# A change to a kernel

A Trainium2 kernel in raw Bass. Each change is traced through the code before it is run; then its result is given, and at the end why.

## The inputs

From the reference program:

~~~python
D_MODEL = 1024
BATCH = 1
SEQ = 256
DEPTH = 2
HEAD_DIM = 64
GROUP_WIDTH = D_MODEL // 2
GROUP_HEADS = GROUP_WIDTH // HEAD_DIM
RW_HEADS = GROUP_HEADS
RW_DIM = GROUP_WIDTH
DECAY_LORA = 64
AAA_LORA = 64
GATE_LORA = 128
RW_GN_EPS = 64e-5
MLA_HEADS = GROUP_HEADS
MLA_NOPE = HEAD_DIM
MLA_ROPE = HEAD_DIM // 2
MLA_V = HEAD_DIM
MLA_Q_RANK = D_MODEL // 4
MLA_KV_RANK = D_MODEL // 8
FOX_HEADS = GROUP_HEADS
FOX_DIM = GROUP_WIDTH
MOBA_HEADS = GROUP_HEADS
MOBA_DIM = GROUP_WIDTH
MOBA_BLOCK = 256
MOBA_TOPK = 3
MOBA_Q_CHUNK = 32
Q_BLOCK = 128
ROPE_THETA = 10000.0
NORM_EPS = 1e-6
D_FF = 256 * ((8 * D_MODEL // 3 + 255) // 256)
N_EXPERTS = 8
TOP_K = 2
D_EXPERT = 7 * D_MODEL // 2
RW_SIZES = (RW_DIM, RW_DIM, RW_DIM, DECAY_LORA, AAA_LORA, GATE_LORA)
RW_COLS = sum(RW_SIZES)
MLA_SIZES = (MLA_Q_RANK, MLA_KV_RANK, MLA_ROPE)
IN0_COLS = RW_COLS + sum(MLA_SIZES)
FOX_SIZES = (FOX_DIM, FOX_DIM, FOX_DIM, FOX_HEADS)
FOX_COLS = sum(FOX_SIZES)
D_MIX = D_MODEL
def setup_inputs(seed=0):
    out = dict(first_inputs(seed))
    for name, value in second_inputs(seed + 1).items():
        if name != "x":
            out[name + "_2"] = value
    return out
def setup_inputs(seed=0):
    import zlib
    import numpy as np
    out = dict(_drawn_inputs(seed))
    spreads = {}
    factors = {'rw_lnx_b_0': 2.743,
     'mla_qnorm_0': 2.702,
     'norm_gain_2': 4.323,
     'conv_b_2': 3.519,
     'gate_a_b_2': 35.868,
     'gate_x_b_2': 26.529}
    for name, (base, spread) in spreads.items():
        noise = np.random.default_rng([zlib.crc32(name.encode()), seed]).standard_normal(out[name].shape)
        drawn = base * np.exp(spread * noise) if base else spread * noise
        out[name] = __import__('jax').numpy.asarray(drawn.astype(out[name].dtype))
    for name, factor in factors.items():
        out[name] = (out[name] * factor).astype(out[name].dtype)
    return out
~~~

## The kernel

This version passes the check below. Parts that the changes do not touch are left out, as marked.

~~~python
from contextlib import ExitStack
import numpy as np
import concourse.bass as bass
from concourse import mybir
F32 = mybir.dt.float32
F32R = mybir.dt.float32r
BF16 = mybir.dt.bfloat16
I32 = mybir.dt.int32
ALU = mybir.AluOpType
ACT = mybir.ActivationFunctionType
AX_X = mybir.AxisListType.X
P = 128
T = 256
TT = T // P
D = 1024
DC = D // P
# ... lines 17 to 20 left out
E = 8
RING = 5
DEEP = 7
SLOT = 2048
# ... lines 25 to 29 left out
QN = 8 * MOE_STEPS
PAIRS = 3
N_EARLY = N_IN0 + N_OUT + N_FFN + N_IN1 + N_OUT
N_MOE = E * MOE_SLOTS
# ... lines 34 to 43 left out
def rope_table(n_rot, theta, period, first=0):
# ... lines 45 to 53 left out
def rope_partner(n_rot, period, first=0):
# ... lines 55 to 92 left out
    for name, rot, theta, period, first in (("mla", 32, 1e4, 128, 64), ("full", 64, 1e4, 64, 0), ("part", 16, 5e5, 64, 0)):
# ... lines 94 to 101 left out
def program(nc, x_dram, const_dram, param_dram, w_dram, out_dram, const_at):
    ctx = ExitStack()
    with ctx:
        def sb(name, cols, dt=F32):
            return ctx.enter_context(nc.sbuf_tensor(name, [P, cols], dt))
        def sem(name):
            return ctx.enter_context(nc.semaphore(name))
        with nc.sbuf_tensor("weight_ring", [P, DEEP * SLOT], F32) as ring:
            pass
        with ExitStack() as over:
            over.enter_context(nc.sbuf_tensor("ring_start", [P, 3 * SLOT], F32))
            scratch_b = over.enter_context(nc.sbuf_tensor("rwkv_scratch", [P, 7168], F32))
        with ExitStack() as over:
            pair_low = [over.enter_context(nc.sbuf_tensor(f"moe_pair_low{i}", [P, 2 * SLOT], F32R)) for i in range(PAIRS)]
# ... lines 116 to 118 left out
        with nc.sbuf_tensor("attention_qk", [P, 2 * NH * T], F32) as mla_qk:
# ... lines 120 to 123 left out
        with nc.sbuf_tensor("moe_down_high0", [P, SLOT], F32R) as down_high0:
            pass
        with nc.sbuf_tensor("late_y_low", [P, DC * T], F32R) as ylo_:
# ... lines 127 to 131 left out
        with nc.sbuf_tensor("late_y_high", [P, DC * T], F32R) as yhi_:
# ... lines 133 to 139 left out
        with ExitStack() as over:
            over.enter_context(nc.sbuf_tensor("parameters_start", [P, par_at["wa2"][0]], F32))
            late_high = [over.enter_context(nc.sbuf_tensor(f"late_high{i}", [P, SLOT], F32R)) for i in range(2)]
        with ExitStack() as over:
            over.enter_context(nc.sbuf_tensor("parameters_first", [P, par_at["wa2"][0]], F32))
            pair_high1 = over.enter_context(nc.sbuf_tensor("moe_pair_high1", [P, 2 * SLOT], F32R))
        assert par_at["wa2"][0] + 2 * SLOT <= par_at["foxbf"][0]
        par = sb("parameters", param_dram.shape[1])
        tiny = sb("tiny", 192)
        zero16 = sb("zero16", P, BF16)
        passes_i = sb("expert_passes", 1, I32)
        ARENA = 15872
        with nc.sbuf_tensor("arena", [P, ARENA], F32) as arena:
            pass
        with ExitStack() as over:
            over.enter_context(nc.sbuf_tensor("arena_start", [P, ARENA - 4 * SLOT - 4 * 512 - T], F32))
            ohT = over.enter_context(nc.sbuf_tensor("onehot_turned", [P, T], F32R))
            hhi = [over.enter_context(nc.sbuf_tensor(f"hidden_high{i}", [P, 512], F32R)) for i in range(2)]
            hlo = [over.enter_context(nc.sbuf_tensor(f"hidden_low{i}", [P, 512], F32R)) for i in range(2)]
            pair_high0 = over.enter_context(nc.sbuf_tensor("moe_pair_high0", [P, 2 * SLOT], F32R))
            down_high1 = over.enter_context(nc.sbuf_tensor("moe_down_high1", [P, SLOT], F32R))
            down_low.append(over.enter_context(nc.sbuf_tensor("moe_down_low1", [P, SLOT], F32R)))
        down_raw = [ring[:, 6 * SLOT:7 * SLOT], arena[:, ARENA - SLOT:ARENA]]
        pair_high, down_high = [pair_high0, pair_high1], [down_high0, down_high1]
# ... lines 164 to 171 left out
        uhi = uhi_[:, :].rearrange("p (c t) -> p c t", c=DC)
        ulo = ulo_[:, :].rearrange("p (c t) -> p c t", c=DC)
        u_parts, y_parts = (uhi, ulo), [x[:, :].rearrange("p (c t) -> p c t", c=DC) for x in (yhi_, ylo_)]
        xhi, xlo = [[x[:, i * D:(i + 1) * D].rearrange("p (c s) -> p c s", c=DC) for i in range(2)] for x in (uhi_, ulo_)]
# ... lines 176 to 183 left out
        def col(name, i):
            a, _ = par_at[name]
# ... lines 186 to 196 left out
        banks = [ctx.enter_context(nc.psum_tensor(f"bank{i}", [P, 512], F32)) for i in range(8)]
# ... lines 198 to 202 left out
        gate_landed, up_landed = [[sem(f"moe_{k}_landed{i}") for i in range(PAIRS)] for k in ("gate", "up")]
        down_landed = [sem(f"moe_down_landed{i}") for i in range(3)]
        late_landed = {i: sem(f"late_weights_landed{i}") for i in (4, 5, 6, 2, 3)}
        high = [sem("weights_high_ready"), sem("late_weights_high_ready")]
        split = [sem("weights_split"), sem("late_weights_split")]
        moe_high_ready, moe_split = sem("moe_weights_high_ready"), sem("moe_weights_split")
# ... lines 209 to 224 left out
        S = {n: sem(n) for n in names}
# ... lines 226 to 244 left out
        A = Channel((0, 1, 6, 7), sem("psum_for_scalar"), sem("scalar_read_psum"))
# ... lines 246 to 260 left out
            def say(self, ins, name):
                self.said[name] = self.said.get(name, 0) + 1
                ins.then_inc(S[name], 1)
# ... lines 264 to 300 left out
        Lg = [att.take(384) for _ in range(NL)]
        PTs = [att.take(384) for _ in range(4)]
        before = Arena(ARENA - (NL + 4) * 384)
        shifted = [before.take(2 * (T + 1)).rearrange("p (j t) -> p j t", j=2) for _ in range(2)]
        std_q, std_kv, kpe_sin, kpe_cos = [before.take(T) for _ in range(4)]
        inv0 = before.take(T)
        raw = [before.take(2 * T) for _ in range(2)]
# ... lines 308 to 340 left out
        fz, fe, fl, fd, fnd = [a1.take(T) for _ in range(5)]
# ... lines 342 to 347 left out
        rank, selm, ex, comb, posm = [am.take(TT * E) for _ in range(5)]
# ... lines 349 to 355 left out
        sigb = [am.take(2 * T) for _ in range(2)]
        hf = [am.take(2 * T) for _ in range(2)]
# ... lines 358 to 365 left out
        cq, ck = [chunks(ah.take(2 * T), 2) for _ in range(2)]
# ... lines 367 to 370 left out
        lr, li, lt = [chunks(ah.take(2 * T), 2) for _ in range(3)]
        la, lu, lq = lr, li, bx
        zl, zb = [ah.take(4 * 384).rearrange("p (h n) -> p h n", h=4) for _ in range(2)]
        zw = zb
        LOGITS = ah.at
        late_Lg = [ah.take(384) for _ in range(NH)]
# ... lines 377 to 396 left out
        def place(n, late=0):
# ... lines 398 to 400 left out
        moe_order = [("gate", 0), ("up", 0), ("gate", 1), ("up", 1)]
        for q in range(QN):
            moe_order += [("down", q - 1)] * (q >= 1) + [("gate", q + 2), ("up", q + 2)] * (q + 2 < QN)
        moe_order.append(("down", QN - 1))
        moe_at = {x: n for n, x in enumerate(moe_order)}
# ... lines 406 to 415 left out
        def moe_row(kind, q):
            e, j = divmod(q, MOE_STEPS)
            at = {"gate": max(3 * j - 1, 0), "up": max(3 * j, 1), "down": min(3 * j + 4, MOE_SLOTS - 1)}[kind]
            return W_MOE + e * MOE_SLOTS + at
        def moe_place(kind, q):
            if kind == "down" and q == QN - 1:
                return ring[:, 2 * SLOT:3 * SLOT], pair_low[1][:, 0:SLOT], pair_high[0][:, 0:SLOT]
            if kind == "down":
                return down_raw[q % 2], down_low[q % 2][:, :], down_high[q % 2][:, :]
            a = SLOT * (kind == "up")
            k = 2 * (q % PAIRS) * SLOT + a
            return ring[:, k:k + SLOT], pair_low[q % PAIRS][:, a:a + SLOT], pair_high[q % 2][:, a:a + SLOT]
        def moe_landing(kind, q):
            if kind == "down" and q == QN - 1:
                return down_landed[2], 1, 1
            if kind == "down":
                return down_landed[q % 2], q // 2 + 1, QN // 2 - q % 2
            k = q % PAIRS
            return (gate_landed if kind == "gate" else up_landed)[k], q // PAIRS + 1, len(range(k, QN, PAIRS))
        block = ctx.enter_context(nc.Block())
        @block.tensor
        def _(pe):
            wn = [0, 0]
            def mm(out, lhsT, rhs, start=True, stop=True):
                return pe.matmul(out, lhsT, rhs, start=start, stop=stop, skip_group_check=True)
            def mm3(out, lhs, rhs, start, stop):
                mm(out, lhs[0], rhs[0], start=start, stop=False)
                mm(out, lhs[0], rhs[1], start=False, stop=False)
                return mm(out, lhs[1], rhs[0], start=False, stop=stop)
            def tr(out, in_):
                return pe.transpose(out, in_, C("ident"))
            def parts(n, late, inner):
                pair = (high_buffer(n, late), split_ring[place(n, late)])
                return [x[:, :].rearrange("p (c n) -> p c n", c=inner) for x in pair]
            operand = {"pieces": 0, "first": {}}
            def operand_split(order=range(DC), pieces=2):
                for i in range(pieces):
                    operand["first"][order[i * DC // pieces]] = operand["pieces"] + i + 1
                operand["pieces"] += pieces
            def operand_piece(c):
                if c in operand["first"]:
# ... lines 457 to 482 stand in the diff
                for c in range(DC):
                    if c % 2 == 0:
                        pe.wait_ge(S["sq_piece"], piece + c // 2 + 1)
                    last = mm(bank[:, 0:T], C("ones"), src[:, c * T:(c + 1) * T], start=(c == 0), stop=(c == DC - 1))
                return last
            def sums_of_sums(bank, src, n, rest=()):
                pe.wait_ge(S["sq_sum"], n)
                chunks_ = (0, 1) + tuple(rest)
                for i, c in enumerate(chunks_):
                    if i == 2:
# ... lines 493 to 511 stand in the diff
                    if i < NH:
                        bank = V.claim(pe)
                        V.fill(scores(i, bank))
                    if between is not None:
# ... lines 516 to 555 left out
            project(V)
            project(V)
            project(V)
# ... lines 559 to 567 left out
            project(V)
            project(V)
            pe.wait_ge(S["kk_sq"], 1)
            head_sums([sq_[:, (GC + c) * T:(GC + c + 1) * T] for c in range(GC)])
            project(V)
# ... lines 573 to 579 left out
            project(V)
            project(V)
# ... lines 582 to 591 left out
            project(V)
# ... lines 593 to 667 left out
            for a in range(TT):
# ... lines 669 to 671 left out
                for n, m in enumerate(LEVELS):
# ... lines 673 to 747 left out
            def out_part(i, j, cs_, bank_ahead=None):
                n = first_out + i
                if bank_ahead is not None:
                    pe.wait_ge(split[0], n + 1)
# ... lines 752 to 755 left out
                cols = slice(j * P, (j + 1) * P)
# ... lines 757 to 779 left out
            def ffn_gu(k, step):
                for g in range(2):
                    n = k + g
                    pe.wait_ge(split[0], n + 1)
                    h, l = parts(n, 0, DC)
                    bank = banks[2 * g + step % 2]
                    if step == 0 and g == 0:
                        pe.wait_ge(A.freed, A.np)
                        mm(bank[:, :], zero16[:, :], zero16[:, 0:1].broadcast_to([P, 512]), stop=False)
                        for c in range(DC):
                            operand_piece(c)
                            for j in range(2):
                                cols = slice(j * P, (j + 1) * P)
# ... lines 793 to 797 left out
                        sums_of_sums(banks[3], squares_low, 3).then_inc(S["std_ready"], 1)
# ... lines 799 to 801 left out
                    for j in range(2):
                        cols = slice(j * P, (j + 1) * P)
# ... lines 804 to 809 left out
            def ffn_down(n, step):
                pe.wait_ge(S["ffn_hid"], step + 1)
                pe.wait_ge(split[0], n + 1)
                h, l = parts(n, 0, 2)
                hh, hl = chunks(hhi[step % 2][:, :], 2), chunks(hlo[step % 2][:, :], 2)
                for f in range(2):
                    for c in range(DC):
                        cols = slice(c * P, (c + 1) * P)
# ... lines 818 to 821 left out
            def ffn_last_down(n, step):
                pe.wait_ge(S["ffn_hid"], step + 1)
                pe.wait_ge(split[0], n + 1)
                h, l = parts(n, 0, 2)
                hh, hl = chunks(hhi[step % 2][:, :], 2), chunks(hlo[step % 2][:, :], 2)
                for c in range(DC):
                    cols = slice(c * P, (c + 1) * P)
# ... lines 829 to 876 left out
            def turned(n, ch=A):
                pe.wait_ge(S["prob_ready"], NH + n + 1)
                bank = ch.claim(pe)
                for lo in (0, P, 2 * P):
                    last = tr(bank[:, lo:lo + P], logits_of(NH + n)[:, lo:lo + P])
                turned_at[n] = (ch.freed, ch.fill(last))
# ... lines 883 to 900 left out
            project(V)
# ... lines 902 to 910 left out
            project(V)
# ... lines 912 to 917 left out
            project(V)
# ... lines 919 to 928 left out
            project(V)
# ... lines 930 to 935 left out
            project(V)
# ... lines 937 to 948 left out
            first_out = wn[0]
# ... lines 950 to 952 left out
            def out_begin(i, ch, ahead=0):
                pe.wait_ge(split[0], first_out + i + 1)
                bank = ch.claim(pe, ahead)[:, :]
                mm(bank, zero16[:, :], zero16[:, 0:1].broadcast_to([P, 512]), stop=False)
                out_banks[i] = bank.rearrange("p (j t) -> p j t", j=2)
            def out_part(i, cs_):
                h, l = parts(first_out + i, 0, DC)
                for c in cs_:
                    pe.wait_ge(S["act_lo"], y_piece + {0: 1, 1: 1, 2: 1, 3: 1, 4: 2, 5: 2, 6: 3, 7: 4}[c])
                    for j in range(2):
                        cols = slice(j * P, (j + 1) * P)
                        last = mm3(out_banks[i][:, j, :], (h[:, c, cols], l[:, c, cols]), (y_parts[0][:, c, :], y_parts[1][:, c, :]),
                                   False, c == DC - 1)
                return last
            def out_end(i, ch, last):
                consumed[0, first_out + i] = (ch.filled, ch.fill(last))
# ... lines 969 to 998 left out
            wn[0] += N_OUT
# ... lines 1000 to 1002 left out
            mm(bank[:, :], zero16[:, :], zero16[:, 0:1].broadcast_to([P, 512]), stop=False)
# ... lines 1004 to 1030 left out
            pe.wait_ge(A.freed, A.np)
            pe.wait_ge(V.freed, V.np)
            pe.wait_ge(flag_ready, 1)
            passes = pe.value_load(passes_i[0:1, 0:1], min_val=1, max_val=2)
            for name in ("moe_gu", "moe_down"):
                mm(banks[4][:, 0:P], zero16[:, :], zero16[:, :]).then_inc(S[name], QN)
            with pe.Fori(0, passes) as ps:
                ex0, steps0, slots0 = pe.snap(ps * E), pe.snap(ps * QN), pe.snap(ps * N_MOE)
                adds0 = pe.snap(ps * (4 * E))
                def gate_up(q):
# ... lines 1041 to 1051 stand in the diff
                    if q:
                        pe.wait_ge(S["moe_hid"], steps0 + q)
                    for f in range(2):
                        last = tr(banks[3][:, f * P:(f + 1) * P], hf[q % 2][:, f * P:(f + 1) * P])
                    last.then_inc(S["moe_tr"], 1)
# ... lines 1057 to 1073 stand in the diff
                    if e >= 2:
                        pe.wait_ge(S["moe_add"], adds0 + 4 * (e - 1))
                    for c4 in range(2):
                        for c in range(4):
                            for a in range(TT):
                                cc = 4 * c4 + c
                                last = mm(banks[6 + c4][:, c * P:(c + 1) * P], ttok[:, a, cc * P:(cc + 1) * P], oh[:, a, :],
                                          start=(a == 0), stop=(a == 1))
                    last.then_inc(S["moe_g"], 1)
                def turn_onehot(e):
                    if e:
                        pe.wait_ge(S["moe_add"], adds0 + 4 * e)
                    for a in range(TT):
                        tr(banks[2][:, a * P:(a + 1) * P], oh[:, a, :])
                    for a in range(TT):
                        last = mm(banks[2][:, T:T + 1], oh[:, a, :], cur[:, 2 + a:3 + a], start=(a == 0), stop=(a == TT - 1))
                    last.then_inc(S["moe_gt"], 1)
                def scatter(e, quarters):
                    pe.wait_ge(S["moe_ohT"], ex0 + (e + 1))
                    for c2 in quarters:
                        bank = banks[(2, 6, 7, 2)[c2]]
                        if c2 % 2 == 0:
                            pe.wait_ge(S["moe_ytok"], ex0 * 2 + (2 * e + 1 + c2 // 2))
                        if c2 == 3:
                            pe.wait_ge(S["moe_add"], adds0 + (4 * e + 1))
                        for c in range(2):
                            cc = 2 * c2 + c
                            out, rows = bank[:, c * T:(c + 1) * T], slice(cc * P, (cc + 1) * P)
                            mm(out, yhi[:, rows], ohT[:, :], stop=False)
                            last = mm(out, ylo[:, rows], ohT[:, :], start=False)
                        last.then_inc(S["moe_sc"], 1)
                gather(0)
                for q in range(QN):
# ... lines 1107 to 1110 left out
                    if q >= 2:
                        down(q - 2)
# ... lines 1113 to 1118 left out
                    if j == 8 and e + 1 < E:
                        gather(e + 1)
                turn(QN - 1)
                down(QN - 2)
                down(QN - 1)
                scatter(E - 1, range(4))
                pe.wait_ge(S["moe_add"], adds0 + 4 * E)
            pe.wait_ge(S["moe_end"], 1)
            for l in range(2):
                operand_split(pieces=4)
                n0 = (3 + l) * NH
                def evacuated(slots_ago=0):
                    pe.wait_ge(A.freed, A.np - slots_ago)
# ... lines 1132 to 1143 left out
                def weighted(h, PT_filled):
                    bank = V.claim(pe)
                    pe.wait_ge(A.freed, PT_filled)
                    for g in (h, h + 1):
                        o = bank[HD * (g % 2):HD * (g % 2) + HD, :]
# ... lines 1149 to 1158 stand in the diff
                    A.fill(sums_of_sums(bank, sq_, 12))
                pe.wait_ge(S["late_inv"], l + 1)
                bank = A.claim(pe)
# ... lines 1162 to 1170 left out
                project(A, 1)
                evacuated(1)
                for h in range(4):
                    b, c = HD * (h % 2), h // 2
                    q, k = cq[b:b + HD, c, :], ck[b:b + HD, c, :]
# ... lines 1176 to 1178 left out
                project(A, 1)
                project(A, 1)
                evacuated(1)
                rope(hq, GC, "part")
                project(A, 1)
                project_tok(A, 1)
                evacuated(1)
                rope(hk, GC, "part")
# ... lines 1187 to 1200 left out
                project(V, 1)
# ... lines 1202 to 1205 left out
                first = turned(1)
                project(V, 1)
# ... lines 1208 to 1218 left out
                weighted(0, first)
                project(V, 1)
# ... lines 1221 to 1224 left out
                project(V, 1)
# ... lines 1226 to 1231 left out
        def _(act):
# ... lines 1233 to 1238 left out
            def hi(n, late=0):
                lands, k = (late_landed if late else landed), place(n, late)
                turn = sum(place(i, late) == k for i in range(n + 1))
                act.wait_ge(lands[k], 16 * turn)
                before = n - (2 if n < N_IN0 and not late else 4)
                if before >= 0 and (late or not N_IN0 <= n < N_IN0 + N_OUT):
                    act.wait_ge(*consumed[late, before])
                a_(high_buffer(n, late)[:, :], raw_slot(k), ACT.Copy).then_inc(high[late], 1)
            def h_parts(k, n):
                if k in pieces_of:
                    act.wait_ge(S["h_piece"], pieces_of[k] + n + 1)
                for c in (2 * n, 2 * n + 1):
                    ins = a_(uhi[:, c, :], hT[:, c, :], ACT.Copy, scale=gain_of(k, c))
                    if c % 2:
                        st.say(ins, "act_hi")
                    else:
                        st.lone(ins)
# ... lines 1256 to 1259 left out
            def h_std(dst, bias=None):
                bank = A.take(act)
                A.free(a_(dst, bank[:, 0:T], ACT.Sqrt, scale=1.0 / D, bias=epscol if bias is None else bias))
# ... lines 1263 to 1268 left out
            def attention(n0, between=None):
                done["attention", n0] = A.nc
                for i in range(NH + LAG):
# ... lines 1272 to 1280 left out
                    if between is not None:
# ... lines 1282 to 1285 left out
            for n in range(4):
                h_parts(0, n)
# ... lines 1288 to 1416 left out
            for n in range(4):
                hi(N_IN0 + 3 + n)
                h_parts(1, n)
                h_squares(1, n, squares_low)
            act.wait_ge(S["std_ready"], 1)
            st.say(a_(inv1, banks[3][:, 0:T], ACT.Sqrt, scale=1.0 / D, bias=epscol), "std_done")
# ... lines 1423 to 1436 left out
            for n in range(4):
                h_parts(2, n)
# ... lines 1439 to 1468 left out
            def taken_turned(n, ch=A):
                done["turned", NH + n] = ch.nc
                bank = ch.take(act)
                ch.free(a_(PTs[n % 4], bank[:, 0:384], ACT.Copy))
# ... lines 1473 to 1541 left out
            passes = act.value_load(passes_i[0:1, 0:1], min_val=1, max_val=2)
            with act.Fori(0, passes) as ps:
                ex0, steps0 = act.snap(ps * E), act.snap(ps * QN)
                turns0 = {n: act.snap(ps * (16 * n)) for n in sorted({moe_landing(*x)[2] for x in moe_order})}
                def moe_hi(kind, q):
                    landing, n, each = moe_landing(kind, q)
                    raw_, _, high_ = moe_place(kind, q)
                    act.wait_ge(landing, turns0[each] + 16 * n)
                    if kind == "down" and q < QN - 1:
                        act.wait_ge(S["moe_down"], steps0 + (QN + q - 1))
                    elif kind == "down":
                        act.wait_ge(S["moe_gu"], steps0 + (QN + QN - 1))
                    else:
                        act.wait_ge(S["moe_gu"], steps0 + (QN + q - 1))
                    if (kind, q) == ("gate", 0):
                        act.wait_ge(S["moe_down"], steps0 + QN)
                    a_(high_, raw_, ACT.Copy).then_inc(moe_high_ready, 1)
                def gathered(e):
                    act.wait_ge(S["moe_g"], ex0 + (e + 1))
                    for o in range(2):
                        at = (e % 2) * D + o * 512
                        a_(uhi_[:, at:at + 512], banks[6 + o][:, :], ACT.Copy).then_inc(S["moe_xh"], 1)
                def hidden_high(q):
                    act.wait_ge(S["moe_tr"], steps0 + (q + 1))
                    a_(hhi[q % 2][:, 0:T], banks[3][:, 0:T], ACT.Copy).then_inc(S["moe_hh"], 1)
                def expert_out(e):
                    act.wait_ge(S["moe_down"], steps0 + (QN + (e + 1) * MOE_STEPS))
                    for o in range(2):
                        a_(yhi[:, o * 512:(o + 1) * 512], banks[4 + o][:, :], ACT.Copy, scale=gslot[:, 0:1]).then_inc(S["moe_yhi"], 1)
                for x in moe_order[:FIRST]:
                    moe_hi(*x)
                gathered(0)
                for x in moe_order[FIRST:BEFORE]:
                    moe_hi(*x)
                for q in range(QN):
# ... lines 1577 to 1587 stand in the diff
                        expert_out(e - 1)
                    if q + 2 < QN:
                        moe_hi("gate", q + 2)
                    if j == 6:
                        act.wait_ge(S["moe_gt"], ex0 + (e + 1))
                        a_(gslot[:, 0:1], banks[2][:, T:T + 1], ACT.Copy).then_inc(S["moe_act"], 1)
                        a_(ohT[:, :], banks[2][:, 0:T], ACT.Copy).then_inc(S["moe_ohT"], 1)
                    if q + 2 < QN:
                        moe_hi("up", q + 2)
                    if j == 8 and e + 1 < E:
                        gathered(e + 1)
# ... lines 1599 to 1608 stand in the diff
                    st.say(ins, "sq_piece")
                else:
                    st.lone(ins)
            hi(2, 1)
            for n in range(4):
                h_squares(5, n, sq_)
            for l in range(2):
                wl = l * (N_IN2 + N_OUT)
                n0 = (3 + l) * NH
                def taken(dst):
                    bank = A.take(act)
                    A.free(a_(dst, bank[:, :], ACT.Copy))
# ... lines 1621 to 1630 left out
                def piece(c):
                    cols = slice(c * T, (c + 2) * T)
                    act.wait_ge(S["y_piece"], st.said.get("late_hi", 0) + 1)
                    st.said["late_hi"] = st.said.get("late_hi", 0) + 1
                    st.say(a_(yhi_[:, cols], yc_[:, cols], ACT.Copy), "act_hi")
                hv0, hv1 = hv[:, :, 0:T], hv[:, :, T:2 * T]
                taken(bx)
                done["conv", l] = A.nc
                done["norm", 5 + l] = h_std(inv3, None if l else tiny[:, 152:153])
                hi(wl + 3, 1)
                taken(cq)
                hi(wl + 4, 1)
                taken(ck)
                if l == 0:
                    done["norm", 4] = h_std(inv4)
                bank = A.take(act)
                st.lone(a_(inv_col[:, 0:1], bank[:, 0:1], ACT.Copy))
# ... lines 1648 to 1659 left out
                taken(hq[:, 0:2, :])
# ... lines 1661 to 1666 left out
                taken(hq[:, 2:4, :])
# ... lines 1668 to 1675 left out
                taken(hk[:, 0:2, :])
                hi(wl + 9, 1)
                taken(hk[:, 2:4, :])
# ... lines 1679 to 1721 left out
                for n in range(4):
                    if wl + 18 + n < N_LATE and n < 3:
                        hi(wl + 18 + n, 1)
                    if l == 0:
                        h_parts(6, n)
# ... lines 1727 to 1729 left out
        def _(dve):
# ... lines 1731 to 1737 left out
            st.lone(dve.memset(zero16[:, :], 0.0))
            st.settle()
            st.say(dve.memset(tiny[:, 134:135], 0.0), "zero_ready")
            def lo(n, late=0):
                dve.wait_ge(high[late], n + 1)
                k = place(n, late)
                high_ = high_buffer(n, late)
                tt(split_ring[k][:, :], raw_slot(k), high_[:, :].bitcast(F32), ALU.subtract).then_inc(split[late], 1)
            def lowest(out, raw, mask, scale, least):
                return dve.tensor_tensor_reduce(out, raw, mask, -scale, 3e38, ALU.add, ALU.min, least)
            def attention(n0, scale, mask, y0, between=None):
                m384 = C(mask)
                for i in range(NH + LAG + 2):
# ... lines 1751 to 1761 left out
                    if between is not None:
# ... lines 1763 to 1767 left out
            def rope(x, n, tables, ta, tb, first=0):
                cos2, sin2 = [t.rearrange("p (o t) -> p o t", o=1).broadcast_to([P, 2, T]) for t in tables]
                ta, tb = chunks(ta, 2), chunks(tb, 2)
                for c in range(first, n, 2):
# ... lines 1772 to 1778 left out
            def x_lo(k, n):
                dve.wait_ge(S["act_hi"], st.said.get("act_lo", 0) + 1)
                for c in (2 * n, 2 * n + 1):
                    ins = stt(ulo[:, c, :], hT[:, c, :], gain_of(k, c), uhi[:, c, :].bitcast(F32), ALU.mult, ALU.subtract)
# ... lines 1783 to 1786 left out
            def add_out(n, ch=V):
                bank = ch.take(dve)
                ch.free(tt(hT[:, 2 * n:2 * n + 2, :], hT[:, 2 * n:2 * n + 2, :], bank[:, :], ALU.add))
                dve.wait_ge(ch.freed, ch.nc)
# ... lines 1791 to 1799 left out
            def late_decay_start():
# ... lines 1801 to 1804 left out
                first, second = [Pm("gains")[:, k * DC:(k + 1) * DC] for k in (4, 5)]
# ... lines 1806 to 1822 left out
            for n in range(4):
                cols = slice(2 * n * T, (2 * n + 2) * T)
# ... lines 1825 to 2086 left out
            def ffn_scaled(s, n):
                dve.wait_ge(S["ffn_gu"], n)
                tt(both(sigb[s]), both(banks[s][:, :]), twice(inv1), ALU.mult).then_inc(S["ffn_scaled"], 1)
                tt(both(hf[s]), both(banks[2 + s][:, :]), twice(inv1), ALU.mult).then_inc(S["ffn_u"], 1)
            def ffn_step(s, n):
# ... lines 2092 to 2095 left out
                cp(hhi[s][:, :], hf[s]).then_inc(S["ffn_hh"], 1)
                dve.wait_ge(S["ffn_hh"], n)
                tt(hlo[s][:, :], hf[s], hhi[s][:, :].bitcast(F32), ALU.subtract).then_inc(S["ffn_hid"], 1)
# ... lines 2099 to 2287 left out
            passes = dve.value_load(passes_i[0:1, 0:1], min_val=1, max_val=2)
            with dve.Fori(0, passes) as ps:
                ex0, steps0, slots0 = dve.snap(ps * E), dve.snap(ps * QN), dve.snap(ps * N_MOE)
                adds0 = dve.snap(ps * (4 * E))
# ... lines 2292 to 2298 left out
                def moe_lo(kind, q):
                    raw_, low_, high_ = moe_place(kind, q)
                    dve.wait_ge(moe_high_ready, slots0 + (moe_at[kind, q] + 1))
                    tt(low_, raw_, high_.bitcast(F32), ALU.subtract).then_inc(moe_split, 1)
                def gathered(e):
                    for o in range(2):
                        at = (e % 2) * D + o * 512
                        dve.wait_ge(S["moe_xh"], ex0 * 2 + (2 * e + o + 1))
                        ins = tt(ulo_[:, at:at + 512], banks[6 + o][:, :], uhi_[:, at:at + 512].bitcast(F32), ALU.subtract)
                        ins.then_inc(S["moe_x" if o else "moe_vec"], 1)
                def hidden(q):
                    dve.wait_ge(S["moe_sig"], steps0 + (q + 1))
                    tt(hf[q % 2][:, 0:T], sigb[q % 2][:, 0:T], banks[q % 2][:, T:2 * T], ALU.mult).then_inc(S["moe_h"], 1)
                def hidden_low(q):
                    dve.wait_ge(S["moe_hh"], steps0 + (q + 1))
                    tt(hlo[q % 2][:, 0:T], banks[3][:, 0:T], hhi[q % 2][:, 0:T].bitcast(F32), ALU.subtract).then_inc(S["moe_hid"], 1)
                def expert_out(e):
                    for o in range(2):
                        cols = slice(o * 512, (o + 1) * 512)
                        dve.wait_ge(S["moe_yhi"], ex0 * 2 + (2 * e + o + 1))
                        stt(ylo[:, cols], banks[4 + o][:, :], gslot[:, 0:1], yhi[:, cols].bitcast(F32), ALU.mult, ALU.subtract)\
                            .then_inc(S["moe_ytok"], 1)
                def add(e, quarters):
                    for c2 in quarters:
                        dve.wait_ge(S["moe_sc"], adds0 + (4 * e + c2 + 1))
                        tt(hT[:, 2 * c2:2 * c2 + 2, :], hT[:, 2 * c2:2 * c2 + 2, :], banks[(2, 6, 7, 2)[c2]][:, :], ALU.add)\
                            .then_inc(S["moe_add"], 1)
                choose(0)
                for x in moe_order[:FIRST]:
                    moe_lo(*x)
                gathered(0)
                for x in moe_order[FIRST:BEFORE]:
                    moe_lo(*x)
                for q in range(QN):
# ... lines 2333 to 2342 stand in the diff
                        expert_out(e - 1)
                    if q + 2 < QN:
                        moe_lo("gate", q + 2)
                        moe_lo("up", q + 2)
# ... lines 2347 to 2352 left out
                    if j == 8 and e + 1 < E:
                        gathered(e + 1)
                hidden_low(QN - 1)
# ... lines 2356 to 2365 stand in the diff
            m01 = C("stick01").rearrange("p (o n) -> p o n", o=1).broadcast_to([P, 4, 384])
            madd = C("stick_add").rearrange("p (o n) -> p o n", o=1).broadcast_to([P, 4, 384])
            for l in range(2):
# ... lines 2369 to 2381 left out
                def piece(c):
                    cols = slice(c * T, (c + 2) * T)
                    dve.wait_ge(S["act_hi"], st.said["act_lo"] + 1)
                    st.say(tt(ylo_[:, cols], yc_[:, cols], yhi_[:, cols].bitcast(F32), ALU.subtract), "act_lo")
# ... lines 2386 to 2516 left out
        def _(pool):
# ... lines 2518 to 2541 left out
        def _(sp):
# ... lines 2543 to 2562 left out
            passes = sp.value_load(passes_i[0:1, 0:1], min_val=1, max_val=2)
# ... lines 2564 to 2580 left out
            for x in moe_order[:FIRST]:
                landing, _, each = moe_landing(*x)
# ... lines 2583 to 2592 left out
            for n in range(4):
                cols = slice(2 * n * T, (2 * n + 2) * T)
                sp.wait_ge(S["out_ready"], n + 1)
                sp.dma_start(out_dram[:, cols], uT_[:, cols]).then_inc(stored, 16)
            sp.wait_ge(stored, 64)
def kernel(**inputs):
# ... lines 2599 to 2603 left out
    def slots(m):
# ... lines 2605 to 2607 left out
    def swiglu_slots(g, u, d):
        g, u, d = slots(g), slots(u), down_slots(d)
        order = [g[0], u[0]]
# ... lines 2611 to 2637 left out
    def rows(m):
# ... lines 2639 to 2672 left out
~~~

## The check

Each version is built for the chip and then run in the instruction-level simulator with its race detector on. The run must end, and the outputs must be finite and agree with the reference within bounds. A version can fail by a data race, a semaphore race, a deadlock, NaN or inf, wrong values, a read of memory that it has not written, or a refusal by the build. The simulator fills memory that was never written with NaN and refuses most reads of bytes that still belong to an earlier tile.

## Change 1, to the kernel above

~~~diff
--- before.py
+++ after.py
@@ -457,26 +457,34 @@
                     pe.wait_ge(S["act_lo"], operand["first"].pop(c))
             def project(ch, late=0, order=range(DC), x=u_parts):
                 n = wn[late]
-                pe.wait_ge(split[late], n + 1)
                 h, l = parts(n, late, DC)
                 bank = ch.claim(pe)[:, :].rearrange("p (j t) -> p j t", j=2)
+                pe.wait_ge(high[late], n + 1)
                 for j in range(2):
                     cols = slice(j * P, (j + 1) * P)
                     for i, c in enumerate(order):
                         operand_piece(c)
-                        last = mm3(bank[:, j, :], (h[:, c, cols], l[:, c, cols]), (x[0][:, c, :], x[1][:, c, :]), i == 0, i == DC - 1)
+                        mm(bank[:, j, :], h[:, c, cols], x[0][:, c, :], start=(i == 0), stop=False)
+                        mm(bank[:, j, :], h[:, c, cols], x[1][:, c, :], start=False, stop=False)
+                    pe.wait_ge(split[late], n + 1)
+                    for i, c in enumerate(order):
+                        last = mm(bank[:, j, :], l[:, c, cols], x[0][:, c, :], start=False, stop=(i == DC - 1))
                 consumed[late, n] = (ch.filled, ch.fill(last))
                 wn[late] += 1
             def project_tok(ch, late=0):
                 n = wn[late]
-                pe.wait_ge(split[late], n + 1)
                 h, l = parts(n, late, DC)
                 bank = ch.claim(pe)[:, :].rearrange("p (a n) -> p a n", a=TT)
+                pe.wait_ge(high[late], n + 1)
                 for a in range(TT):
                     rows = slice(a * P, (a + 1) * P)
                     for c in range(DC):
                         operand_piece(c)
-                        last = mm3(bank[:, a, :], (uhi[:, c, rows], ulo[:, c, rows]), (h[:, c, :], l[:, c, :]), c == 0, c == DC - 1)
+                        mm(bank[:, a, :], uhi[:, c, rows], h[:, c, :], start=(c == 0), stop=False)
+                        mm(bank[:, a, :], ulo[:, c, rows], h[:, c, :], start=False, stop=False)
+                    pe.wait_ge(split[late], n + 1)
+                    for c in range(DC):
+                        last = mm(bank[:, a, :], uhi[:, c, rows], l[:, c, :], start=False, stop=(c == DC - 1))
                 consumed[late, n] = (ch.filled, ch.fill(last))
                 wn[late] += 1
             def sums(bank, src, piece):
@@ -493,19 +501,30 @@
                         pe.wait_ge(S["sq_piece"], 32)
                     last = mm(bank[:, 0:T], C("ones"), src[:, c * T:(c + 1) * T], start=(i == 0), stop=(i == len(chunks_) - 1))
                 return last
-            def project_first(ch, order=range(DC), x=u_parts, late=0):
-                n = wn[late]
-                pe.wait_ge(split[late], n + 1)
-                h, l = parts(n, late, DC)
+            def project_high(ch, n, order, x, late):
+                h, _ = parts(n, late, DC)
                 bank = ch.claim(pe)
                 mm(bank[:, :], zero16[:, :], zero16[:, 0:1].broadcast_to([P, 512]), stop=False)
-                for i, c in enumerate(order):
+                pe.wait_ge(high[late], n + 1)
+                for c in order:
                     operand_piece(c)
                     for j in range(2):
-                        cols = slice(j * P, (j + 1) * P)
-                        last = mm3(bank[:, j * T:(j + 1) * T], (h[:, c, cols], l[:, c, cols]), (x[0][:, c, :], x[1][:, c, :]), False, i == DC - 1)
+                        for part in x:
+                            mm(bank[:, j * T:(j + 1) * T], h[:, c, j * P:(j + 1) * P], part[:, c, :], start=False, stop=False)
+                return bank
+            def project_low(ch, bank, n, order, x, late):
+                _, l = parts(n, late, DC)
+                pe.wait_ge(split[late], n + 1)
+                for i, c in enumerate(order):
+                    for j in range(2):
+                        last = mm(bank[:, j * T:(j + 1) * T], l[:, c, j * P:(j + 1) * P], x[0][:, c, :], start=False, stop=(i == DC - 1))
                 consumed[late, n] = (ch.filled, ch.fill(last))
-                wn[late] += 1
+            def project_first(ch, order=range(DC), x=u_parts, late=0, slots=1):
+                first = wn[late]
+                slot_banks = [project_high(ch, first + i, order, x, late) for i in range(slots)]
+                for i, bank in enumerate(slot_banks):
+                    project_low(ch, bank, first + i, order, x, late)
+                wn[late] += slots
             def attention(scores, v, n0, between=None):
                 prob = {}
                 for i in range(NH + LAG + 2):
@@ -1041,11 +1060,14 @@
                     e = q // MOE_STEPS
                     if q % MOE_STEPS == 0:
                         pe.wait_ge(S["moe_x"], ex0 + (e + 1))
+                    h, l = [x[:, :].rearrange("p (g c n) -> p c g n", g=2, c=DC) for x in (pair_high[q % 2], pair_low[q % PAIRS])]
+                    pe.wait_ge(moe_high_ready, slots0 + (moe_at["up", q] + 1))
+                    for c in range(DC):
+                        for x in (xhi[e % 2], xlo[e % 2]):
+                            mm(banks[q % 2][:, :], x[:, c, :], h[:, c], start=(c == 0 and x is xhi[e % 2]), stop=False)
                     pe.wait_ge(moe_split, slots0 + (moe_at["up", q] + 1))
-                    h, l = [x[:, :].rearrange("p (g c n) -> p c g n", g=2, c=DC) for x in (pair_high[q % 2], pair_low[q % PAIRS])]
                     for c in range(DC):
-                        last = mm3(banks[q % 2][:, :], (xhi[e % 2][:, c, :], xlo[e % 2][:, c, :]), (h[:, c], l[:, c]),
-                                   c == 0, c == DC - 1)
+                        last = mm(banks[q % 2][:, :], xhi[e % 2][:, c, :], l[:, c], start=False, stop=(c == DC - 1))
                     last.then_inc(S["moe_gu"], 1)
                 def turn(q):
                     pe.wait_ge(S["moe_h"], steps0 + (q + 1))
@@ -1057,17 +1079,19 @@
                 def down(q):
                     e, j = divmod(q, MOE_STEPS)
                     pe.wait_ge(S["moe_hid"], steps0 + (q + 1))
-                    pe.wait_ge(moe_split, slots0 + (moe_at["down", q] + 1))
+                    pe.wait_ge(moe_high_ready, slots0 + (moe_at["down", q] + 1))
                     if j == 0 and e:
                         pe.wait_ge(S["moe_ytok"], ex0 * 2 + 2 * e)
                     _, low_, high_ = moe_place("down", q)
                     h, l = [x.rearrange("p (f n) -> p f n", f=2) for x in (high_, low_)]
-                    for f in range(2):
-                        rows = slice(f * P, (f + 1) * P)
-                        for o in range(2):
-                            cols = slice(o * 512, (o + 1) * 512)
-                            last = mm3(banks[4 + o][:, :], (hhi[q % 2][:, rows], hlo[q % 2][:, rows]), (h[:, f, cols], l[:, f, cols]),
-                                       j == 0 and f == 0, False)
+                    halves = [(f, slice(f * P, (f + 1) * P), banks[4 + o], slice(o * 512, (o + 1) * 512))
+                              for f in range(2) for o in range(2)]
+                    for f, rows, bank, cols in halves:
+                        mm(bank[:, :], hhi[q % 2][:, rows], h[:, f, cols], start=(j == 0 and f == 0), stop=False)
+                        mm(bank[:, :], hlo[q % 2][:, rows], h[:, f, cols], start=False, stop=False)
+                    pe.wait_ge(moe_split, slots0 + (moe_at["down", q] + 1))
+                    for f, rows, bank, cols in halves:
+                        last = mm(bank[:, :], hhi[q % 2][:, rows], l[:, f, cols], start=False, stop=False)
                     last.then_inc(S["moe_down"], 1)
                 def gather(e):
                     pe.wait_ge(S["onehot"], ex0 + (e + 1))
@@ -1149,10 +1173,9 @@
                         mm(o[:, 0:T], hv[:, 0, g * HD:(g + 1) * HD], late_PT[g][:, 0:T], stop=False)
                         last = mm(o[:, P:T], hv[:, 1, g * HD:(g + 1) * HD], late_PT[g][:, T:T + P], start=False)
                     V.fill(last)
-                project_first(A, late=1)
+                project_first(A, late=1, slots=2)
                 bank = A.claim(pe)
                 A.fill(sums_of_sums(bank, squares_low, 9 + 6 * l))
-                project(A, 1)
                 project(A, 1)
                 if l == 0:
                     bank = A.claim(pe)
@@ -1577,11 +1600,12 @@
                     e, j = divmod(q, MOE_STEPS)
                     if q == QN - 1:
                         moe_hi("down", q - 1)
-                        moe_hi("down", q)
                     act.wait_ge(S["moe_gu"], steps0 + (QN + q + 1))
                     a_(sigb[q % 2][:, 0:T], banks[q % 2][:, 0:T], ACT.Silu).then_inc(S["moe_sig"], 1)
                     if q >= 1:
                         hidden_high(q - 1)
+                    if q == QN - 1:
+                        moe_hi("down", q)
                     if 1 <= q < QN - 1:
                         moe_hi("down", q - 1)
                     if e and j == 1:
@@ -1599,10 +1623,10 @@
                 hidden_high(QN - 1)
                 expert_out(E - 1)
             hi(0, 1)
+            for n in range(4):
+                act.wait_ge(S["moe_add"], act.snap(passes * (4 * E) + (n - 3)))
+                h_parts(5, n)
             hi(1, 1)
-            act.wait_ge(S["h_ready"], 1)
-            for n in range(4):
-                h_parts(5, n)
             for c in range(DC):
                 ins = a_(squares_low[:, c * T:(c + 1) * T], hT[:, c, :], ACT.Square, scale=late_root[:, c:c + 1])
                 if c % 2:
@@ -2333,10 +2357,11 @@
                     e, j = divmod(q, MOE_STEPS)
                     if q == QN - 1:
                         moe_lo("down", q - 1)
-                        moe_lo("down", q)
                     hidden(q)
                     if q >= 1:
                         hidden_low(q - 1)
+                    if q == QN - 1:
+                        moe_lo("down", q)
                     if 1 <= q < QN - 1:
                         moe_lo("down", q - 1)
                     if e and j == 1:
@@ -2356,10 +2381,9 @@
                 expert_out(E - 1)
                 add(E - 1, range(4))
             st.say(dve.memset(tiny[:, 160:161], 0.0), "moe_end")
-            st.say(dve.memset(tiny[:, 156:157], 0.0), "h_ready")
-            lo(0, 1)
             for n in range(4):
                 x_lo(5, n)
+            lo(0, 1)
             lo(1, 1)
             lo(2, 1)
             m384 = C("dilated")
~~~

### Trace

1. The hunks, in order.
   - `project` and `project_tok`: wait on `high[late]`, run the high products, then wait on `split[late]` and run the low products, per half bank.
   - `project_first`: split into `project_high` and `project_low`, with `slots`; every high part runs before any low part.
   - `gate_up`: high products wait on `moe_high_ready`, low ones on `moe_split`; banks 0 and 1.
   - `down`: the same split; banks 4 and 5.
   - Late loop on the tensor queue: `project_first(A, late=1, slots=2)`, and one `project(A, 1)` removed after the sums.
   - ACT and DVE, last MoE trip: the preparation of `("down", QN-1)` moves later.
   - ACT: `h_parts(5, n)` waits on `moe_add` per quarter instead of `h_ready`; `hi(1, 1)` moves after it.
   - DVE: the `h_ready` memset is gone; `lo(0, 1)` follows `x_lo(5, n)`.

2. `project`: can the second half's start flag damage the first? Half j=0 finishes its high and low products before j=1 issues `start=(i == 0)`. The Trainium skill's PSUM page says `first_mm` clears bits over the bank, not data, so the finished half survives. `l` is read only after `split[late] >= n + 1`, and `h` after `high[late] >= n + 1`. In `project_tok` the roles swap but the waits match. Both close.

3. `gate_up`: the old early `moe_split` wait also implied that DVE had run `hidden(q-2)`, which reads `banks[q % 2]`. Does anything still order that read? For q=2 bank 0 is reused. `moe_high_ready` for `("up", 2)` comes from ACT after its own Silu of trip 0, but says nothing of DVE. `turn(0)` does: it waits `moe_h >= steps0 + 1`, which `hidden(0)` increments. The loop's printed end, `turn(QN - 1)` after the loop, fits `turn(q-1)` following `gate_up(q)`, so `turn(0)` precedes `gate_up(2)`; the exact call line is left out. A middle trip q=50 rests on `turn(48)` likewise.

4. High buffer reuse: `moe_hi("gate", q+2)` waits `moe_gu >= steps0 + QN + q + 1`, which means `gate_up(q)` is complete, including its low products after `moe_split`. DVE's read of the high buffer precedes that split increment. Closed for both readers. Start flags: only `xhi` at c=0 starts, over the whole 512-column bank.

5. `down`: the halves visit (f,o) = (0,0), (0,1), (1,0), (1,1); only f=0 at j=0 starts a bank, and the low pass uses `start=False`. Each of banks 4 and 5 is started once. The `moe_ytok` wait still precedes the first write of a new expert.

6. Last trip, `("down", QN-1)`: does its later place change a semaphore number? `moe_order` ends with down QN-2, down QN-1, and both engines still issue them in that order. ACT needs `moe_gu >= steps0 + 2*QN - 1`, reached after `gate_up(QN-2)`. `hidden_high(QN-2)` needs `turn(QN-2)`, which does not depend on down QN-1. No cycle appears.

7. `h_parts(5, n)`: quarter n of the last expert is added when `moe_add` reaches 4E*passes - 4 + n + 1, that is 4E*passes + (n-3). For n=0 this is minus 3, for n=3 it is the full count. Each quarter writes `hT` chunks 2n and 2n+1, exactly those read. Earlier readers of `uhi` on the tensor queue precede the scatter whose add is awaited. `x_lo` still waits on `act_hi`. Whether another engine waits on `h_ready` is in lines left out.

8. The late loop, banks. `project_high` calls `ch.claim(pe)` with no second argument, and the list comprehension calls it twice before any `ch.fill`. Do the two calls return different banks? `Channel` itself is left out, but its use shows the counter: `out_begin` has `bank = ch.claim(pe, ahead)[:, :]` with `ahead=0`, opens banks before `out_end` fills them, and `out_part` carries a `bank_ahead`. An ahead argument has a purpose only if a claim does not advance and a fill does. On that reading both slots get the same bank k.

9. Following it: slot 0 zeroes bank k with the `zero16` matmul and accumulates its high products. Slot 1 zeroes the same bank again, destroying them, and accumulates its own. `project_low` for slot 0 then adds and calls `ch.fill(last)`, which releases bank k to ACT. ACT's `taken(bx)` reads `bank[:, :]` of k on that count. Meanwhile the tensor queue issues `project_low` for slot 1 into the same k; its only wait is `split[late]`, which says nothing about ACT's read. No printed wait on `A.freed` stands between. The PSUM page says a TensorE write against a ScalarE read in one bank and quadrant is a collision. This is an unordered pair.

10. The order of fills, independent of step 8. Before, the tensor queue filled slot 0, the sums, slot 1, slot 2, matching ACT's `taken(bx)`, `h_std(inv3, ...)`, `taken(cq)`, `taken(ck)`. After, it fills slot 0, slot 1, sums, slot 2. The ACT sequence is not altered in the diff. So even with distinct banks, `h_std` would take the square root of a projection, which may be negative and give NaN, and `cq` would receive the sums of squares. No printed line closes this.

11. Weighing: the MoE hunks and the early `h_parts` close. The late `project_first(..., slots=2)` fails on every schedule. If the claim does not advance, as the `ahead` uses indicate, the forecast is a race on the shared A bank between the second `project_low` and ACT's copy, met before the misordered `h_std`. If the claim did advance, NaN from the misordered square root would be the likely result. The race is ranked first.

Verdict before the run: it fails with a data race (chance of passing: 3 in 100).

### Result

The version failed with a data race.

~~~text
PsumBankConflict: PSUM bank conflict (core 0): Activation READ(bank0) and the earlier PE WRITE(bank0) both use PSUM bank 0, partitions 0-31, and nothing orders them: the earlier instruction is PE instruction #8386 and engine Activation is only synchronized with PE instructions through #8370.
Prior Instruction I-10637 :  PE Matmult out=[dt.float32@bank0_set+256:[[512, 128], [1, 256]]] in=[dt.float32r@operand_high_set+1792:[[2048, 128], [1, 256]], dt.float32r@split_ring5_set+1920:[[2048, 128], [1, 128]]] start_tensor_calc=False stop_tensor_calc=True tile_size=(128, 128) tile_position=(0, 0)  update:S[psum_for_scalar]++1
Current Instruction I-15822 : ACT Activation wait:S[psum_for_scalar]>=85 out=[dt.float32@arena_set+6656:[[15872, 128], [1, 512]]] in=[dt.float32@bank0_set:[[512, 128], [1, 512]], 0, 1, 0] func=ActivationFunctionType.Copy  update:S[scalar_read_psum]++1
~~~

## Trying a fix

Steps 8 and 9 found it: bank0 went to both slots. #8370 ends slot 0's low pass and satisfies psum_for_scalar>=85; PE #8386, sixteen products later, ends slot 1's on split_ring5, unordered with ACT's copy. The repair needs a separate bank and step 10's order.

~~~diff
--- before.py
+++ after.py
@@ -502,7 +502,7 @@
                     last = mm(bank[:, 0:T], C("ones"), src[:, c * T:(c + 1) * T], start=(i == 0), stop=(i == len(chunks_) - 1))
                 return last
-            def project_high(ch, n, order, x, late):
+            def project_high(ch, n, order, x, late, ahead):
                 h, _ = parts(n, late, DC)
-                bank = ch.claim(pe)
+                bank = ch.claim(pe, ahead)
                 mm(bank[:, :], zero16[:, :], zero16[:, 0:1].broadcast_to([P, 512]), stop=False)
                 pe.wait_ge(high[late], n + 1)
@@ -520,8 +520,10 @@
                         last = mm(bank[:, j * T:(j + 1) * T], l[:, c, j * P:(j + 1) * P], x[0][:, c, :], start=False, stop=(i == DC - 1))
                 consumed[late, n] = (ch.filled, ch.fill(last))
-            def project_first(ch, order=range(DC), x=u_parts, late=0, slots=1):
+            def project_first(ch, order=range(DC), x=u_parts, late=0, slots=1, between=None):
                 first = wn[late]
-                slot_banks = [project_high(ch, first + i, order, x, late) for i in range(slots)]
+                slot_banks = [project_high(ch, first + i, order, x, late, i + int(i > 0 and between is not None)) for i in range(slots)]
                 for i, bank in enumerate(slot_banks):
+                    if i == 1 and between is not None:
+                        between()
                     project_low(ch, bank, first + i, order, x, late)
                 wn[late] += slots
@@ -1174,7 +1176,8 @@
                         last = mm(o[:, P:T], hv[:, 1, g * HD:(g + 1) * HD], late_PT[g][:, T:T + P], start=False)
                     V.fill(last)
-                project_first(A, late=1, slots=2)
-                bank = A.claim(pe)
-                A.fill(sums_of_sums(bank, squares_low, 9 + 6 * l))
+                def first_sums():
+                    bank = A.claim(pe)
+                    A.fill(sums_of_sums(bank, squares_low, 9 + 6 * l))
+                project_first(A, late=1, slots=2, between=first_sums)
                 project(A, 1)
                 if l == 0:
~~~

Slot 0, the sums and slot 1 take offsets 0, 1 and 2 from the same fill count, and fill in the order in which ACT takes them. Both high passes still come first. Each low pass and the sums keep their former wait order. The left-out claim likely accepts an offset of 2; if not, a bank clash or a deadlock follows. A left-out waiter on h_ready, or another fault hidden behind this one, is the larger risk. Chance of passing: 77 in 100.

The patched version ran through, but was refused by a rule of the check.

~~~text
negative_wait: it waits on a semaphore against a negative constant, or a register that may be negative, for which a chip waits for ever: leave such a wait out: ['Activation_tmp_15787', 'Activation_tmp_15792', 'Activation_tmp_15797']
~~~

### A second try, on top of the first

The first fault is gone: the run completed with the separate banks and the restored fill order. A rule of the check now refuses another part of the change, which the race had hidden. It names three Activation waits. These are likely n = 0, 1 and 2 of `act.snap(passes * (4 * E) + (n - 3))`, the only three such waits that add a negative constant, -3, -2 and -1. With `passes` at 1 or 2 the counts are at least 29, but the rule evidently treats such a register as one that may be negative. A repair that leaves the additions to `moe_add` as they are can form a count without a negative addend, at least 32*passes - 3 + n and at most 32*passes. With 31*passes for n = 0 and 1, and 31*passes + 1 for n = 2, the counts are 31, 31, 32 for one pass and 62, 62, 63 for two. The last quarter keeps 32*passes.

~~~diff
--- before.py
+++ after.py
@@ -1628,5 +1628,5 @@
             hi(0, 1)
             for n in range(4):
-                act.wait_ge(S["moe_add"], act.snap(passes * (4 * E) + (n - 3)))
+                act.wait_ge(S["moe_add"], act.snap(passes * (4 * E - int(n < 3)) + int(n == 2)))
                 h_parts(5, n)
             hi(1, 1)
~~~

The needed counts are 29, 30, 31, 32 for one pass and 61, 62, 63, 64 for two; every new count reaches its need, and none exceeds the additions made. So no quarter is read early and no wait is unreachable. Waits before the last addition remain, as the change intended. Only positive factors and non-negative addends are left, like the fourth wait, which was not named. The risk is a rule or output bound not yet reported. Chance of passing: 91 in 100.

The patched version passed the check.

The run confirms separate banks and matching fill order; the offset of 2 was a guess at the left-out `Channel`. It was not run on a chip. Race and misordering are cured and both early high passes kept. The new `moe_add` waits over-order: with one pass quarters 0, 1 and 2 wait for 31, 31 and 32 instead of 29, 30 and 31, with two passes quarter 0 for 62 instead of 61. That gives up some overlap.

## Why change 1 failed

A claim without an offset gives the bank of the next fill, so accumulations opened together need different offsets, and fills must come in the order of the reader's takes. The run bears out this reading of the left-out `Channel`. Before the change, each slot was filled before the next claim, with the sums between the two slots.

The second fault has its own rule: a wait may not use a negative constant or a register that the check cannot show to be non-negative. The refused counts were 29 to 31 or 61 to 63 in value, so the form of the sum was refused. The second try therefore answers a rule of the check and removes no wait that the chip could not have met.

On a chip, the PSUM page says a TensorE write and a ScalarE read in one bank and quadrant at the same time raise `PSUM_COLLISION`, with mostly wrong reads. Overlap or not, the slot's sum is already lost.

The trace in hindsight. The forecast was right, by the right cause. Steps 8 and 9 decided it, although step 8 rested on `Channel`, which is left out, and inferred from `ahead` that a claim does not advance. Step 3 also leaned on left-out call lines for `turn`. Step 10's second fault was not run to; the patched version puts the sums back between the two slots' fills. Step 7 had the counts right, but did not ask whether the check accepts a wait built with a negative addend. Step 11 therefore went too far in saying that the early `h_parts` closes: its ordering does, but the check refused its waits.

To carry over. When a change opens several accumulations on a rotating PSUM channel before closing any, check whether the claim or the fill advances the bank, and that the consumer's takes follow the new order of fills. Where a wait's count is computed at run time, check that its form cannot be taken for a negative one.
